# A change to a kernel

A Trainium2 kernel in raw Bass. Each change is traced through the code before it is run; then its result is given, and at the end why.

## The inputs

From the reference program:

~~~python
D_MODEL = 1024
BATCH = 1
SEQ = 1024
DEPTH = 2
DEC_BATCH = 8
DEC_SEQ = 16
PAST_LEN = 512
CHUNK = 64
N_MIXERS = 2
N_A = (DEPTH + 1) // 2
N_B = DEPTH // 2
A_HEADS = 16
A_KV_HEADS = 4
A_HEAD_DIM = D_MODEL // A_HEADS
A_GROUP = A_HEADS // A_KV_HEADS
IDX_HEADS = 8
IDX_DIM = 64
TOPK_MAX = 256
Q_BLOCK = 128
A_SPLITS = [A_HEADS * A_HEAD_DIM, A_KV_HEADS * A_HEAD_DIM, A_KV_HEADS * A_HEAD_DIM,
            IDX_HEADS * IDX_DIM, IDX_DIM, IDX_HEADS]
A_IN = sum(A_SPLITS)
GLA_HEADS = 4
GLA_DK = D_MODEL // 2 // GLA_HEADS
GLA_DV = D_MODEL // GLA_HEADS
GLA_RANK = 16
GLA_TAU = 16.0
GLA_CHUNK = 64
B_SPLITS = [GLA_HEADS * GLA_DK, GLA_HEADS * GLA_DK, GLA_HEADS * GLA_DV, D_MODEL, GLA_RANK]
B_IN = sum(B_SPLITS)
D_FF = 4 * D_MODEL
EPS = 1e-6
kernel_name = 'dsa_gla_streaming_encoder_step'
_drawn_inputs = setup_inputs
def setup_inputs(seed: int = 0) -> dict:
    key = jax.random.key(seed)
    ks = jax.random.split(key, 20)
    f32 = jnp.float32
    nrm = lambda k, shp, s: jax.random.normal(k, shp, f32) * s
    return {
        'x_prompt': nrm(ks[0], (BATCH, SEQ, D_MODEL), 1.0),
        'x_sample': nrm(ks[1], (DEC_BATCH, DEC_SEQ, D_MODEL), 1.0),
        'cache_k': nrm(ks[2], (N_A, DEC_BATCH, PAST_LEN, A_KV_HEADS, A_HEAD_DIM), 1.0),
        'cache_v': nrm(ks[3], (N_A, DEC_BATCH, PAST_LEN, A_KV_HEADS, A_HEAD_DIM), 1.0),
        'cache_kidx': nrm(ks[4], (N_A, DEC_BATCH, PAST_LEN, IDX_DIM), 1.0),
        'state_gla': nrm(ks[5], (N_B, DEC_BATCH, GLA_HEADS, GLA_DK, GLA_DV), 1.0),
        'norm_mix': 1.0 + nrm(ks[6], (DEPTH, D_MODEL), 0.01),
        'norm_ffn': 1.0 + nrm(ks[7], (DEPTH, D_MODEL), 0.01),
        'norm_final': 1.0 + nrm(ks[8], (D_MODEL,), 0.01),
        'a_w_in': nrm(ks[9], (N_A, D_MODEL, A_IN), D_MODEL ** -0.5),
        'a_w_o': nrm(ks[10], (N_A, A_HEADS * A_HEAD_DIM, D_MODEL), (A_HEADS * A_HEAD_DIM) ** -0.5),
        'b_w_in': nrm(ks[11], (N_B, D_MODEL, B_IN), D_MODEL ** -0.5),
        'b_w_a2': nrm(ks[12], (N_B, GLA_RANK, GLA_HEADS * GLA_DK), GLA_RANK ** -0.5),
        'b_b_a': nrm(ks[13], (N_B, GLA_HEADS * GLA_DK), 0.1),
        'b_norm': 1.0 + nrm(ks[14], (N_B, GLA_DV), 0.01),
        'b_w_o': nrm(ks[15], (N_B, GLA_HEADS * GLA_DV, D_MODEL), (GLA_HEADS * GLA_DV) ** -0.5),
        'ffn_w_up': nrm(ks[16], (DEPTH, D_MODEL, D_FF), D_MODEL ** -0.5),
        'ffn_w_down': nrm(ks[17], (DEPTH, D_FF, D_MODEL), D_FF ** -0.5),
    }
def setup_inputs(seed=0):
    import zlib
    import numpy as np
    out = dict(_drawn_inputs(seed))
    spreads = {}
    factors = {}
    for name, (base, spread) in spreads.items():
        noise = np.random.default_rng([zlib.crc32(name.encode()), seed]).standard_normal(out[name].shape)
        drawn = base * np.exp(spread * noise) if base else spread * noise
        out[name] = __import__('jax').numpy.asarray(drawn.astype(out[name].dtype))
    for name, factor in factors.items():
        out[name] = (out[name] * factor).astype(out[name].dtype)
    return out
~~~

## The kernel

This version passes the check below. Parts that the changes do not touch are left out, as marked.

~~~python
from contextlib import ExitStack
import numpy as np
import concourse.bass as bass
from concourse import mybir
F32 = mybir.dt.float32
F32R = mybir.dt.float32r
U32 = mybir.dt.uint32
ACT = mybir.ActivationFunctionType
ALU = mybir.AluOpType
AX = mybir.AxisListType
P = 128
D = 1024
KB = D // P
SEQ, DEC_B, DEC_T, PAST = 1024, 8, 16, 512
NT_P = SEQ // P
NT = NT_P + 1
TOK = NT * P
# ... lines 18 to 20 left out
HEADS, KVH, HD = 16, 4, 64
IH, ID = 8, 64
TOPK_P, TOPK_S = 256, (PAST + DEC_T) // 4
CHUNK = 64
A_IN = HEADS * HD + 2 * KVH * HD + IH * ID + ID + IH
GH, DK, DV, RANK = 4, 128, 256, 16
# ... lines 27 to 29 left out
CW = 256
# ... lines 31 to 36 left out
def bc(ap, n):
    return ap.rearrange("(a n) -> a n", a=1).broadcast_to([P, n])
class Block:
# ... lines 40 to 49 left out
    def sb(self, name, shape, dt=F32):
        return self.ctx.enter_context(self.nc.sbuf_tensor(f"{self.name}_{name}", shape, dt))
    def ps(self, name, shape, dt=F32):
        return self.ctx.enter_context(self.nc.psum_tensor(f"{self.name}_{name}", shape, dt))
    def sem(self, name):
        self.sems.append(self.nc.alloc_semaphore(f"{self.name}_{name}"))
        return self.sems[-1]
class Shared:
    def __init__(self, nc, ctx, name, ident, weights=True):
        def sb(what, shape, dt=F32):
            return ctx.enter_context(nc.sbuf_tensor(f"{name}_{what}", shape, dt))
        self.ident, self.sb = ident, sb
        self.xhi, self.xlo = sb("xT_hi", [P, KB, TOK], F32R), sb("xT_lo", [P, KB, TOK], F32R)
# ... lines 63 to 65 left out
        sb = self.sb
        self.raw = sb("w_raw", [P, 2, KB, CW])
        self.whi, self.wlo = sb("w_hi", [P, 2, KB, CW], F32R), sb("w_lo", [P, 2, KB, CW], F32R)
class TokenStage:
    XS = 4
    def __init__(self, b, sh, tag="", src_dram=None, src_sb=None, ready=None, gamma=None, y=None):
# ... lines 72 to 77 left out
        if y is None:
            self.psT = b.ps(tag + "psT", [P, 2, 512])
# ... lines 80 to 117 left out
    def act_hi(self, e, t):
        for half in range(2):
            e.wait_ge(self.t_done, 2 * t + half + 1)
            e.activation(self.sh.xhi[:, 4 * half:4 * half + 4, t * P:(t + 1) * P],
                         self.psT[:, half, :].rearrange("p (k c) -> p k c", k=4), ACT.Copy).then_inc(self.hi_done, 1)
# ... lines 123 to 147 left out
    def dve_lo(self, e, t):
        for half in range(2):
            e.wait_ge(self.hi_done, 2 * t + half + 1)
            cols = slice(t * P, (t + 1) * P)
            e.tensor_tensor(self.sh.xlo[:, 4 * half:4 * half + 4, cols],
                            self.psT[:, half, :].rearrange("p (k c) -> p k c", k=4),
                            self.sh.xhi[:, 4 * half:4 * half + 4, cols].bitcast(F32), ALU.subtract).then_inc(self.lo_done, 1)
    def pe_transpose(self, e, t):
# ... lines 156 to 160 left out
        for half in range(2):
            if t >= 1:
                e.wait_ge(self.lo_done, 2 * t + half - 1)
            for k in range(4):
                kk = 4 * half + k
                mm = e.transpose(self.psT[:, half, k * P:(k + 1) * P], src[:, kk * P:(kk + 1) * P], self.sh.ident[:, :])
# ... lines 167 to 176 left out
class Gemm:
    NB = 4
    def __init__(self, b, sh, chunks, preset, slot0=0, h=None, residual=None, next_w=None):
# ... lines 180 to 195 left out
        for ci, c in enumerate(chunks):
# ... lines 197 to 207 left out
        for x, u in enumerate(u for u in units if u["op"] == "silu"):
# ... lines 209 to 233 left out
    def act_w_hi(self, act, ci):
# ... lines 235 to 240 left out
        act.activation(self.sh.whi[:, self.slot(ci), :, 0:M], self.sh.raw[:, self.slot(ci), :, 0:M], ACT.Copy).then_inc(self.whi_done, 1)
# ... lines 242 to 248 left out
    def sp_load_res(self, sp, u):
        if self.residual is not None:
            if u["i"] >= self.NB:
                sp.wait_ge(self.unit_out, u["i"] - self.NB + 1)
            c0 = u["c"] * CW
            sp.dma_start(self.res[:, u["i"] % self.NB, :], self.residual(u["t"])[:, c0:c0 + CW])\
# ... lines 255 to 298 left out
    def act_evacuate(self, act, u):
# ... lines 300 to 302 left out
        act.activation(self.stage[0:m, s, 0:n], self.acc[0:m, s, 0:n], ACT.Copy, scale=scale).then_inc(self.unit_out, 1)
# ... lines 304 to 309 left out
    def dve_evacuate(self, dve, u):
# ... lines 311 to 313 left out
        if u["op"] == "resid":
            cols = self.h[:, u["t"], u["c"] * CW:u["c"] * CW + n]
            if self.residual is not None:
                dve.wait_ge(self.res_in[s], 16 * (i // self.NB + 1))
                dve.tensor_tensor(cols, src, self.res[:, s, 0:n], ALU.add).then_inc(self.unit_out, 1)
            else:
                dve.tensor_tensor(cols, src, cols, ALU.add).then_inc(self.unit_out, 1)
# ... lines 321 to 460 left out
def mlp_phase(nc, name, sh, h, w_up, w_down, next_gamma, next_w=None, y=None):
# ... lines 462 to 465 left out
    with Block(nc, name) as b:
# ... lines 467 to 469 left out
        hid_hi, hid_lo = b.sb("hid_hi", [P, FB, TOK], F32R), b.sb("hid_lo", [P, FB, TOK], F32R)
# ... lines 471 to 489 left out
        with nc.Block() as block:
# ... lines 491 to 499 left out
            def _(act):
                act.dma_start(up_raw, up_src(1)).then_inc(up_in, 16)
                def body(i, first, last):
# ... lines 503 to 505 left out
                    act.activation(dn_hi, dn_raw, ACT.Copy).then_inc(dn_hi_done, 1)
# ... lines 507 to 518 left out
                    act.activation(up_hi, up_raw, ACT.Copy).then_inc(up_hi_done, 1)
# ... lines 520 to 552 left out
            def _(pe):
                w_up_s, w_dn_s = (up_hi, up_lo), (dn_hi, dn_lo)
                x_s, hid_s = (sh.xhi, sh.xlo), (hid_hi, hid_lo)
                def body(i, first, last):
# ... lines 557 to 571 left out
                    for v in range(DU):
                        t, half = v // 2, v % 2
# ... lines 574 to 578 left out
                        for k in range(FB):
                            for a, c in TERMS:
                                mm = pe.matmul(dn_acc[:, v % 3, :], hid_s[c][:, k, t * P:(t + 1) * P],
                                               w_dn_s[a][:, k, half * 512:(half + 1) * 512],
# ... lines 583 to 585 left out
                        if last and y is None and half == 1 and t >= 2:
# ... lines 587 to 592 left out
            def _(dve):
                def body(i, first, last):
# ... lines 595 to 604 left out
                    for v in range(DU):
                        t, half = v // 2, v % 2
                        cols = h[:, t, half * 512:(half + 1) * 512]
                        dve.wait_ge(dn_done, i * DU + (v + 1))
                        dve.tensor_tensor(cols, dn_acc[:, v % 3, :], cols, ALU.add).then_inc(added, 1)
                        if last and half == 1:
# ... lines 611 to 621 left out
NUMBER = {t: x for x, t in enumerate(CHOICE)}
# ... lines 623 to 648 left out
def project_and_score_phase(nc, name, sh, chunks, preset, slot0, qiT, wt, ki_out, score):
    with Block(nc, name) as b:
# ... lines 651 to 653 left out
        ki_hi, ki_lo = b.sb("ki_hi", [P, SEQ], F32R), b.sb("ki_lo", [P, SEQ], F32R)
# ... lines 655 to 657 left out
        rl = b.sb("relu", [P, RR, SEQ])
# ... lines 659 to 662 left out
        w_done, turned, ki_hi_done, ki_lo_done = b.sem("w_done"), b.sem("turned"), b.sem("ki_hi_done"), b.sem("ki_lo_done")
# ... lines 664 to 684 left out
        with nc.Block() as block:
            @block.sync
            def _(sp):
# ... lines 688 to 699 left out
                sp.dma_start(w_raw[:, :, :], wt[0:SEQ, :].rearrange("(t p) c -> p t c", p=P)).then_inc(w_loaded, 16)
# ... lines 701 to 734 left out
            def _(pe):
                pe.wait_ge(ki_loaded, 32)
                for r in range(2):
                    for c in range(4):
                        mm = pe.transpose(slot[:, r, 0, c * P:(c + 1) * P],
                                          kiin[:, 4 * r + c, :, :].rearrange("p r d -> p (r d)"), sh.ident[:, :])
                    mm.then_inc(turned, 1)
                pe.wait_ge(ki_lo_done, 2)
                n = 0
                for kind, t, ih in plan:
                    if kind == "unit":
                        gm.pe_unit(pe, t)
                    elif kind == "index":
# ... lines 748 to 751 left out
                        L = (t + 1) * P
                        k = 1 if L <= 512 else 2
                        for j in range(k):
                            cols = slice(j * L // k, (j + 1) * L // k)
                            for x, keys in enumerate((ki_hi, ki_lo)):
                                mm = pe.matmul(slot[:, n % 2, j, 0:L // k], q_split[:, NUMBER[t] % 2, ih, :], keys[:, cols],
# ... lines 758 to 761 left out
            def _(act):
                def q_hi(x):
# ... lines 764 to 766 left out
                    act.activation(q_split[:, x % 2, :, :], q_in[:, x % 2, :, :], ACT.Copy).then_inc(q_hi_done, 1)
                for r in range(2):
                    act.wait_ge(turned, r + 1)
                    act.activation(ki_hi[:, r * 512:(r + 1) * 512], slot[:, r, 0, :], ACT.Copy).then_inc(ki_hi_done, 1)
# ... lines 771 to 776 left out
                for kind, t, ih in plan:
# ... lines 778 to 781 left out
                    elif kind == "index":
                        L = (t + 1) * P
# ... lines 784 to 792 left out
            def _(dve):
                dve.wait_ge(w_loaded, 16)
                dve.tensor_scalar(w[:, :, :], w_raw[:, :, :], IH ** -0.5, None, ALU.mult).then_inc(w_done, 1)
                for r in range(2):
                    dve.wait_ge(ki_hi_done, r + 1)
                    cols = slice(r * 512, (r + 1) * 512)
                    dve.tensor_tensor(ki_lo[:, cols], slot[:, r, 0, :], ki_hi[:, cols].bitcast(F32), ALU.subtract)\
# ... lines 800 to 821 left out
def attention_phase(nc, name, ident, qT, k_out, v_out, score, cache_k, cache_v, k_new, v_new, s_bias, o, begun):
    SAMPLE = NT_P
    ORDER = [SAMPLE, 7, 6, 5, 4, 1, 3, 0, 2]
    PROMPT = [t for t in ORDER if t != SAMPLE]
    GH4 = HEADS // KVH
    PAIRS, PB, L_S = KVH // 2, PAST // P, PAST + DEC_T
    assert DEC_B * PAIRS == HEADS
    SR = 3
    N = NT * HEADS
    tile_at = lambda n: ORDER[n // HEADS]
    start_of = {t: HEADS * i for i, t in enumerate(ORDER)}
# ... lines 833 to 847 stand in the diff
    STORES = lambda t: PAIRS * 2 * GH4 if t == SAMPLE else 1
    def stored_before(i):
        return 16 * sum(STORES(ORDER[j]) for j in range(i % 2, i, 2))
    left = [t for t in CHOICE for _ in range(ROUNDS - begun.get(t, 0))]
    late = [t for t in CHOICE if t in left]
    rounds_at, slack = [], 0.0
    for n in range(N):
        t = tile_at(n)
        slack += 2.2 if t == SAMPLE else 0.33 * (t + 1) - 0.25
        now = []
        while left and len(now) < 4 and n < start_of[left[0]] and (
                slack > 0 or left.count(left[0]) > 3 * (start_of[left[0]] - 1 - n)):
            slack -= 0.27 * (left[0] + 1) + 0.1
            now.append(left.pop(0))
        rounds_at.append(now)
# ... lines 863 to 874 stand in the diff
        open_ = b.sb("open", [P, T0, T0 * P])
        LR = 4
        lg = b.sb("logits", [P, LR, SEQ])
        probs_T = b.sb("probs_T", [P, 2, SEQ])
        nm = b.sb("neg_max", [P, 4])
        den, rden = b.sb("den", [P, 4, GH4]), b.sb("rden", [P, 2, GH4])
        ot = b.sb("o_tile", [P, 2, D])
        slot = b.ps("slot", [P, 2, 2, 512])
        psT = b.ps("psT", [P, 2, 512])
        pv = b.ps("pv", [P, 2, GH4, P])
        k_loaded, v_loaded, new_in = b.sem("k_loaded"), b.sem("v_loaded"), b.sem("new_in")
        q_loaded = [b.sem("q_loaded0"), b.sem("q_loaded1")]
# ... lines 887 to 893 stand in the diff
        rden_done, o_done = b.sem("rden_done"), b.sem("o_done")
        o_stored = [b.sem("o_stored0"), b.sem("o_stored1")]
        with nc.Block() as block:
            @block.sync
            def _(sp):
                def load_q(x):
                    t = PROMPT[x]
                    if x >= 2:
                        sp.wait_ge(q_hi_done, x - 1)
                        sp.wait_ge(q_lo_done, x - 1)
                    for r in range(2):
                        sp.dma_start(q_in[r * HD:(r + 1) * HD, x % 2, :, :],
                                     qT[:, t * P:(t + 1) * P].rearrange("(h d) n -> d h n", d=HD))\
                            .then_inc(q_loaded[x % 2], 16)
                def load_stream(s):
                    last = start_of[SAMPLE] + (s - SR + 1) * PAIRS - 1
                    if s >= SR:
                        sp.wait_ge(turned, key_bank[last] + 1)
                    sp.dma_start(ck[:, s % SR, :, :], cache_k[s].rearrange("(k p) c -> p k c", p=P)).then_inc(ck_in[s % SR], 16)
# ... lines 913 to 930 stand in the diff
                load_q(1)
                for s in range(SR, DEC_B):
                    load_stream(s)
                for i, t in enumerate(ORDER):
                    if t != SAMPLE and prompt_no[t] + 2 < NT_P:
                        load_q(prompt_no[t] + 2)
                    sp.wait_ge(o_done, outs(KVH * (i + 1)))
                    if t != SAMPLE:
                        sp.dma_start(o[t * P:(t + 1) * P, :], ot[:, i % 2, :]).then_inc(o_stored[i % 2], 16)
                        continue
                    rows = o[SEQ:TOK, :].rearrange("(s t) (a c) -> a t s c", t=DEC_T, a=PAIRS)
                    for r in range(2):
                        for g in range(GH4):
                            p0, c0 = r * HD + g * DEC_T, (r * GH4 + g) * HD
                            tile = ot[p0:p0 + DEC_T, i % 2, :].rearrange("p (s a d) -> p s a d", a=PAIRS, d=HD)
                            for a in range(PAIRS):
                                sp.dma_start(rows[a][:, :, c0:c0 + HD], tile[:, :, a, :]).then_inc(o_stored[i % 2], 16)
# ... lines 948 to 950 left out
            def _(pool):
                pool.memset(q_s[:, :, :, :], 0.0).then_inc(qs_zero, 1)
                pool.memset(open_[:, :, :], 0.0).then_inc(opened, 1)
                pool.wait_ge(opened, 1)
                for t in range(T0):
                    pool.memset(open_[0:CHUNK, t, (t + 1) * P - CHUNK:(t + 1) * P], NEG).then_inc(opened, 1)
                pool.wait_ge(opened, 1 + T0)
                for x in range(NT_P):
                    pool.wait_ge(q_hi_done, x + 1)
                    pool.tensor_tensor(q_split[HD:P, x % 2, :, :], q_in[HD:P, x % 2, :, :],
# ... lines 961 to 985 stand in the diff
                                          ident[:, :])
                    mm.then_inc(turned, 1)
                def logits(n):
                    t, L, hd = tile_at(n), length(n), n % HEADS
                    if n >= 2:
                        pe.wait_ge(masked, n - 1)
# ... lines 992 to 997 stand in the diff
                            mm = pe.matmul(slot[:, n % 2, j, c0:c0 + rhs.shape[1]], q_s[:, pair, s, :], rhs,
                                           start=True, stop=True)
                    else:
# ... lines 1001 to 1006 stand in the diff
                                mm = pe.matmul(slot[:, n % 2, j, 0:L // k], q_split[:, x % 2, hd, :],
                                               keys[:, hd // GH4, cols], start=(y == 0), stop=(y == 1))
                    mm.then_inc(qk_done, 1)
# ... lines 1010 to 1017 stand in the diff
                        mm.then_inc(turned, 1)
                def values(n):
                    t, dst = tile_at(n), pv[:, n // GH4 % 2, n % GH4, :]
                    pe.wait_ge(turned_out, bank_of[n][-1] + 1)
                    if n >= 2 * GH4 and n % GH4 == 0:
                        pe.wait_ge(o_done, outs(n // GH4 - 1))
# ... lines 1024 to 1029 stand in the diff
                        mm = pe.matmul(dst, probs_T[0:DEC_T, n % 2, PAST:PAST + P], nv[:, s, pair * P:(pair + 1) * P],
                                       start=False, stop=True)
                    else:
                        pair = n % HEADS // (2 * GH4)
                        if n == start_of[PROMPT[0]]:
                            pe.wait_ge(v_loaded, 16)
                        for j in range(t + 1):
                            mm = pe.matmul(dst, probs_T[:, n % 2, j * P:(j + 1) * P],
                                           vin[:, j, pair * P:(pair + 1) * P], start=(j == 0), stop=(j == t))
                    mm.then_inc(pv_done, 1)
                for n in range(-1, N + 3):
                    if n + 1 in key_bank:
# ... lines 1042 to 1047 stand in the diff
                        values(n - 3)
            @block.scalar
            def _(act):
                def q_hi(x):
                    act.wait_ge(q_loaded[x % 2], 32 * (x // 2 + 1))
# ... lines 1053 to 1065 stand in the diff
                    if n >= 2:
                        act.wait_ge(qk_done, n - 1)
                    act.activation(ckT[:, n % 2, :], psT[:, i % 2, :], ACT.Copy).then_inc(turned_out, 1)
                def turn_out(n):
                    for x, i in enumerate(bank_of[n]):
                        act.wait_ge(turned, i + 1)
                        if n >= 2:
                            act.wait_ge(pv_done, n - 1)
                        c0, c1 = 4 * x * P, min(4 * (x + 1) * P, length(n))
                        rows = P if (c1 - c0) % P == 0 else c1 - c0
                        cols = max(c1 - c0, P)
                        act.activation(probs_T[0:rows, n % 2, c0:c0 + cols], psT[0:rows, i % 2, 0:cols], ACT.Copy)\
                            .then_inc(turned_out, 1)
# ... lines 1079 to 1086 stand in the diff
                    if 0 <= n < N:
                        t, L = tile_at(n), length(n)
                        act.wait_ge(masked, n + 1)
                        if n >= 4 * GH4:
                            act.wait_ge(rden_done, n // GH4 - 3)
                        x = lg[:, n % LR, 0:L]
                        act.activation(x, x, ACT.Exp, bias=nm[:, n % 4:n % 4 + 1], scale=-1.0,
                                       accum_out=den[:, n // GH4 % 4, n % GH4:n % GH4 + 1]).then_inc(exp_done, 1)
                        if n % HEADS == HEADS - 1 and t != SAMPLE and prompt_no[t] + 2 < NT_P:
# ... lines 1096 to 1114 stand in the diff
                    dve.wait_ge(exp_done, GH4 * (g + 1))
                    dve.reciprocal(rden[:, g % 2, :], den[:, g % 4, :]).then_inc(rden_done, 1)
                    dve.wait_ge(rden_done, g + 1)
                    dve.wait_ge(pv_done, GH4 * (g + 1))
                    if x == 0 and stored_before(i):
                        dve.wait_ge(o_stored[i % 2], stored_before(i))
                    dst = ot[:, i % 2, x * GH4 * HD:(x + 1) * GH4 * HD].rearrange("p (h d) -> p h d", d=HD)
                    by = rden[:, g % 2, :].unsqueeze(2).broadcast_to([P, GH4, HD])
                    if ORDER[i] == SAMPLE:
                        for r in range(2):
                            half = slice(r * HD, (r + 1) * HD)
                            dve.tensor_tensor(dst[half], pv[half, g % 2, :, half], by[half], ALU.mult).then_inc(o_done, 1)
                    else:
                        dve.tensor_tensor(dst, pv[:, g % 2, :, (x % 2) * HD:(x % 2 + 1) * HD], by, ALU.mult)\
                            .then_inc(o_done, 1)
                for n in range(N + 4):
                    if n < N:
                        t, L = tile_at(n), length(n)
                        dve.wait_ge(qk_done, n + 1)
                        if n == start_of[t] and t < T0:
                            dve.wait_ge(opened, 1 + T0)
                        if n == start_of[t] and t in late:
                            dve.wait_ge(ch.bias_done, late.index(t) + 1)
                        if n >= LR:
                            dve.wait_ge(turned, bank_of[n - LR][-1] + 1)
                            dve.wait_ge(exp_done, n - LR + 1)
                        bias = s_bias[:, stream(n)[0], :] if t == SAMPLE else open_[:, t, 0:L] if t < T0 else ch.scores(t)
# ... lines 1142 to 1147 stand in the diff
                        finish(n // GH4 - 1)
def sample_choice_phase(nc, name, ident, qiT, wt, cache_ki, ki_new, same_frame, bias):
    L = PAST + DEC_T
    PB = PAST // P
    with Block(nc, name) as b:
        frame_of, rows_of = b.sb("frame_of", [P, DEC_B, P]), b.sb("rows_of", [P, DEC_B, P])
        qi = b.sb("qi", [ID, DEC_B, IH, DEC_T])
        w_raw, w = b.sb("w_raw", [P, DEC_B]), b.sb("w", [P, DEC_B])
        cki = b.sb("cki", [P, DEC_B, PB, ID])
# ... lines 1157 to 1162 left out
        psT, psN = b.ps("psT", [P, 2, 512]), b.ps("psN", [P, 512])
        ki_in, idx_in, w_in, rows_in, w_done = b.sem("ki_in"), b.sem("idx_in"), b.sem("w_in"), b.sem("rows_in"), b.sem("w_done")
        turned, turned_out = b.sem("turned"), b.sem("turned_out")
# ... lines 1166 to 1171 left out
        with nc.Block() as block:
            @block.sync
            def _(sp):
# ... lines 1175 to 1177 left out
                for hh in range(IH):
                    sp.dma_start(qi[:, :, hh, :],
                                 qiT[hh * ID:(hh + 1) * ID, SEQ:TOK].rearrange("d (b t) -> d b t", t=DEC_T)).then_inc(idx_in, 16)
                for hh in range(IH):
                    sp.dma_start(w_raw[hh * DEC_T:(hh + 1) * DEC_T, :],
                                 wt[SEQ:TOK, hh:hh + 1].rearrange("(b t) a -> t (b a)", t=DEC_T),
# ... lines 1184 to 1190 left out
            def _(pe):
                pe.wait_ge(ki_in, 16 * (1 + DEC_B))
                pe.transpose(psN[0:ID, 0:P], nki[:, :], ident[:, :]).then_inc(turned, 1)
                def turn_ki(s):
                    if s >= 2:
                        pe.wait_ge(turned_out, s)
                    for k in range(PB):
                        mm = pe.transpose(psT[0:ID, s % 2, k * P:(k + 1) * P], cki[:, s, k, :], ident[:, :])
                    mm.then_inc(turned, 1)
                def add_scores(s):
# ... lines 1201 to 1204 left out
                    pe.matmul(slot[:, 1, 1, 0:DEC_T], sel[:, s % 2, :], rl[:, s % 2, PAST:L],
                              start=(s == 0), stop=(s == DEC_B - 1)).then_inc(summed, 1)
                turn_ki(0)
                for s in range(DEC_B):
# ... lines 1209 to 1212 left out
                    pe.wait_ge(turned_out, s + 2)
# ... lines 1214 to 1217 left out
                    pe.matmul(slot[:, 0, 1, 0:DEC_T], lhs, nkiT[:, s * DEC_T:(s + 1) * DEC_T], start=True, stop=True)\
# ... lines 1219 to 1232 left out
            def _(act):
                act.wait_ge(turned, 1)
                act.activation(nkiT[:, :], psN[0:ID, 0:P], ACT.Copy).then_inc(turned_out, 1)
                def ki_out(s):
                    act.wait_ge(turned, s + 2)
                    if s >= 2:
                        act.wait_ge(qi_done, s - 1)
                    act.activation(ckiT[:, s % 2, :], psT[0:ID, s % 2, :], ACT.Copy).then_inc(turned_out, 1)
# ... lines 1241 to 1248 left out
                for s in range(DEC_B):
                    act.wait_ge(spread, s + 1)
                    act.activation(bias[:, s, :].rearrange("p (j n) -> p j n", j=2), both(slot[:, s % 2, :, :]),
                                   ACT.Copy).then_inc(spread_out, 1)
# ... lines 1253 to 1274 left out
def same_frame_table():
    m = np.zeros((2, P, DEC_B, P), np.float32)
    for s in range(DEC_B):
        for x in range(P // DEC_T):
            for f in range(DEC_T):
                m[0, x * DEC_T + f, s, s * DEC_T + f] = 1.0
                m[1, s * DEC_T + f, s, x * DEC_T + f] = 1.0
    return m
def project_and_level_phase(nc, name, sh, chunks, slot0, qT, kT, aT, w_a2, b_a, masks, starts, ends, A_d, qe_d, kdT_d):
# ... lines 1284 to 1286 left out
    with Block(nc, name) as b:
# ... lines 1288 to 1310 left out
        def levels_of(t):
            return [i for i, w in enumerate(LEVELS) if t < NT_P or 2 * w <= DEC_T]
        level_list = [(t, i) for t in range(NT) for i in levels_of(t)]
        product_list = [(t, i) for t in range(NT) for i in [NL] + levels_of(t)]
        lev_no = {x: n for n, x in enumerate(level_list)}
        g_no = {x: m for m, x in enumerate(product_list)}
# ... lines 1317 to 1330 left out
        for t in range(NT):
            for x, i in enumerate([NL] + levels_of(t)):
# ... lines 1333 to 1346 left out
            step("turned", t), step("store", t)
# ... lines 1348 to 1351 left out
        with nc.Block() as block:
            @block.sync
            def _(sp):
                def load(t):
                    i, cols = t % 2, slice(t * P, (t + 1) * P)
                    if t >= 2:
                        sp.wait_ge(z_done, t - 1)
                    sp.dma_start(a[0:RANK, i, :], aT[:, cols]).then_inc(in_a[i], 16)
# ... lines 1360 to 1364 left out
                    sp.dma_start(q[:, i, :, :], qT[:, cols].rearrange("(h p) n -> p h n", p=P)).then_inc(in_qk[i], 16)
                    sp.dma_start(k[:, i, :, :], kT[:, cols].rearrange("(h p) n -> p h n", p=P)).then_inc(in_qk[i], 16)
# ... lines 1367 to 1371 left out
                sp.dma_start(start[:, :, :], starts.rearrange("(a r) n -> a r n", a=1).broadcast_to([P, 2, HW])).then_inc(const_in, 16)
                sp.dma_start(mask[:, :, :], masks.rearrange("l s t -> s l t")).then_inc(const_in, 16)
                load(1)
                for kind, x, *_ in plan:
# ... lines 1376 to 1379 left out
                    elif kind == "store":
                        i, rows = x % 2, slice(x * P, (x + 1) * P)
# ... lines 1382 to 1427 left out
            def _(pe):
                for kind, t, *more in plan:
# ... lines 1430 to 1442 left out
                    elif kind == "product":
# ... lines 1444 to 1450 left out
                        for hd in range(GH):
                            cols = slice(hd * P, (hd + 1) * P)
                            if i == NL:
                                lhs, rhs = k[:, t % 2, hd, :], q[:, t % 2, hd, :]
                            else:
                                lhs = rhs = X[:, lev_no[t, i] % XR, cols]
                            mm = pe.matmul(G[:, m % 2, cols], lhs, rhs, start=True, stop=True)
                        mm.then_inc(g_done, 1)
                    elif kind == "turn":
# ... lines 1460 to 1462 left out
                        for hd in range(GH):
                            cols = slice(hd * P, (hd + 1) * P)
                            mm = pe.transpose(tp[:, cols], kd[:, cols], sh.ident[:, :])
                        mm.then_inc(kd_turned, 1)
            @block.scalar
            def _(act):
                gm.act_w_hi(act, 1)
                for kind, t, *_ in plan:
# ... lines 1471 to 1493 left out
                    elif kind == "from_start":
# ... lines 1495 to 1498 left out
                        w = P if t < NT_P else DEC_T
# ... lines 1500 to 1506 left out
                    elif kind == "turned":
# ... lines 1508 to 1510 left out
                        act.activation(kdT[:, t % 2, :], tp[:, :], ACT.Copy).then_inc(kdT_done, 1)
            @block.vector
            def _(dve):
                dve.wait_ge(const_in, 16 * 2)
                for kind, t, *more in plan:
# ... lines 1516 to 1526 left out
                    elif kind == "dist":
# ... lines 1528 to 1534 left out
                        ref = bs[:, :, 0, w - 1:w].broadcast_to([P, HW // (2 * w), w])
                        dve.tensor_tensor(ds[:, :, 0, :], ref, bs[:, :, 0, :], ALU.subtract).then_inc(dist_done, 1)
                        dve.tensor_tensor(ds[:, :, 1, :], bs[:, :, 1, :], ref, ALU.subtract).then_inc(dist_done, 1)
                    elif kind == "product":
                        i, m = more[0], g_no[t, more[0]]
                        dve.wait_ge(g_done, m + 1)
                        mk = mask[:, i, :].unsqueeze(1).broadcast_to([P, GH, P])
# ... lines 1542 to 1549 left out
                    elif kind == "to_end":
                        if t >= 1:
                            dve.wait_ge(eend_done, t)
                        w = P if t < NT_P else DEC_T
                        bs = bcum[:, t % 2, :].rearrange("p (n w) -> p n w", w=w)
                        ref = bs[:, :, w - 1:w].broadcast_to([P, HW // w, w])
                        dve.tensor_tensor(d_end[:, :].rearrange("p (n w) -> p n w", w=w), ref, bs, ALU.subtract)\
                            .then_inc(dend_done, 1)
def state_phase(nc, name, sh, A_d, qe_d, kdT_d, v, g, ends, b_norm, state, stream_of, prompt_state, sample_state):
    HW = GH * P
    R = 3
    with Block(nc, name) as b:
# ... lines 1562 to 1571 left out
        mhalf_done, qs_zero = b.sem("mhalf_done"), b.sem("qs_zero")
# ... lines 1573 to 1575 left out
        qs_done, kds_done = b.sem("qs_done"), b.sem("kds_done")
# ... lines 1577 to 1580 left out
        with nc.Block() as block:
            @block.sync
            def _(sp):
                def load(t):
                    i, rw = t % R, slice(t * P, (t + 1) * P)
# ... lines 1586 to 1612 left out
            def _(pool):
                pool.memset(mhalf[:, :], -0.5).then_inc(mhalf_done, 1)
                pool.wait_ge(mhalf_done, 1)
                def gates(t):
# ... lines 1617 to 1623 left out
                    pool.tensor_tensor(x, x, bn[:, :].unsqueeze(1).broadcast_to([P, GH, DV]), ALU.mult)\
                        .then_inc(gate_done, 1)
                gates(0)
                for t in range(NT):
# ... lines 1628 to 1635 left out
                    if t == 1:
                        pool.memset(qe_s[:, :, :, :], 0.0).then_inc(qs_zero, 1)
                    if t == NT_P - 2:
                        pool.wait_ge(qs_zero, 1)
                        pool.wait_ge(att_in[NT_P % R], 48 * (NT_P // R + 1))
                        for s in range(DEC_B):
                            cols = slice(s * DEC_T, (s + 1) * DEC_T)
                            src = qe[:, NT_P % R, :].rearrange("p (h n) -> p h n", h=GH)
                            pool.tensor_copy(qe_s[:, s, :, cols], src[:, :, cols]).then_inc(qs_done, 1)
            @block.tensor
            def _(pe):
# ... lines 1647 to 1656 left out
                for t in range(NT):
# ... lines 1658 to 1661 left out
                    else:
                        pe.wait_ge(qs_done, DEC_B)
# ... lines 1664 to 1667 left out
                    for hd in range(GH):
                        cols, vs = slice(hd * P, (hd + 1) * P), vt[:, t % R, hd * DV:(hd + 1) * DV]
                        mm = pe.matmul(op[:, t % 2, hd, :], A[:, t % R, cols], vs, start=True, stop=(t == 0))
                        if 1 <= t < NT_P:
                            if hd == 0:
                                pe.wait_ge(S_done, GH * t)
                            mm = pe.matmul(op[:, t % 2, hd, :], qe[:, t % R, cols], S[:, (t - 1) % 2, hd, :],
# ... lines 1675 to 1711 left out
            def _(dve):
# ... lines 1713 to 1725 left out
                def post(t):
# ... lines 1727 to 1730 left out
                    for hd in range(GH):
                        cols = slice(hd * DV, (hd + 1) * DV)
                        dve.scalar_tensor_tensor(og[:, t % 2, cols], op[:, t % 2, hd, :], rstd[:, t % 2, hd:hd + 1],
                                                 gate[:, t % 2, cols], ALU.mult, ALU.mult).then_inc(og_done, 1)
# ... lines 1735 to 1769 left out
def scan_starts():
    c = np.arange(GH * P)
    return np.stack([c % P != 0, c % DEC_T != 0]).astype(np.float32)
def stream_rows():
    return (np.arange(P)[:, None] // DEC_T == np.arange(DEC_B)[None, :]).astype(np.float32)
def encoder(nc, x_prompt, x_sample, cache_k, cache_v, cache_kidx, state_gla, norm_mix, norm_ffn, norm_final,
# ... lines 1776 to 1787 left out
    def dram(name, rows, cols):
        return nc.dram_tensor(name, (rows, cols), F32, kind="Internal").ap()
    qT, qiT, wt, o = dram("qT", D, TOK), dram("qiT", IH * ID, TOK), dram("wt", TOK, IH), dram("o", TOK, D)
    gq, gk, ga = dram("gq", GH * DK, TOK), dram("gk", GH * DK, TOK), dram("ga", RANK, TOK)
    gv, gg, hd = dram("gv", TOK, D), dram("gg", TOK, D), dram("hd", TOK, D)
    A_d, qe_d, kdT_d = dram("A", TOK, GH * P), dram("qe", TOK, GH * P), dram("kdT", TOK, GH * P)
    def either(p, s):
        return lambda t: p[t * P:(t + 1) * P, :] if t < NT_P else s[:, :]
    def to_T(dst, r0, cols=CW):
        return lambda u: [(dst[r0 + u["j"]:r0 + u["j"] + u["m"], u["g"] * GW:(u["g"] + 1) * GW],
                           lambda s, m=u["m"]: s[0:m, :])]
    def to_N(tile, c0=0, n=CW, s0=0):
        return lambda u: [(tile(u["t"])[:, c0:c0 + n], lambda s: s[:, s0:s0 + n])]
    def both(f, g):
        return lambda u: f(u) + g(u)
    def chunk(w, c0, n, form, op, out):
        return dict(w=w[:, c0:c0 + n], form=form, op=op, out=out)
    with ExitStack() as ctx:
        ident = ctx.enter_context(nc.sbuf_tensor("ident", [P, P], F32))
        ident_in = ctx.enter_context(nc.semaphore("ident_in"))
        with nc.Block() as block:
            @block.sync
            def _(sp):
                sp.dma_start(ident[:, :], ident_table).then_inc(ident_in, 16)
                sp.wait_ge(ident_in, 16)
        tile_of = lambda d: (lambda t: d[t * P:(t + 1) * P, :])
        QW, KW, IW = HEADS * HD, KVH * HD, IH * ID
# ... lines 1815 to 1821 left out
        rest += [chunk(w0, c, CW, "T", HD ** -0.5, to_T(qT, c)) for c in range(0, QW, CW)]
        with ExitStack() as scope:
            score = scope.enter_context(nc.sbuf_tensor("score", [P, SCORE_AT[NT_P]], F32))
            s_bias = scope.enter_context(nc.sbuf_tensor("s_bias", [P, DEC_B, PAST + DEC_T], F32))
            with ExitStack() as inner:
                sh = Shared(nc, inner, "proj0", ident)
                gemm_phase(nc, "proj0a", sh, first, src_dram=either(xp, xs), gamma=norm_mix[0], next_w=rest[0]["w"])
                sample_choice_phase(nc, "schoice", ident, qiT, wt, cache_kidx[0], ki_s, same_frame, s_bias)
                begun = project_and_score_phase(nc, "proj0b", sh, rest, True, len(first) % 2, qiT, wt, ki_p, score)
            attention_phase(nc, "att", ident, qT, k_p, v_p, score, c_k, c_v, k_s, v_s, s_bias, o, begun)
# ... lines 1832 to 1839 left out
        with ExitStack() as scope:
            sh = Shared(nc, scope, "mid", ident)
# ... lines 1842 to 1851 left out
        sh = Shared(nc, ctx, "end", ident, weights=False)
# ... lines 1853 to 1861 left out
OUTPUTS = [(1, SEQ, D), (DEC_B, DEC_T, D), (1, 1, SEQ, KVH, HD), (1, 1, SEQ, KVH, HD), (1, 1, SEQ, ID),
           (1, 1, GH, DK, DV), (1, DEC_B, DEC_T, KVH, HD), (1, DEC_B, DEC_T, KVH, HD), (1, DEC_B, DEC_T, ID),
           (1, DEC_B, GH, DK, DV)]
def kernel(**inputs):
# ... lines 1866 to 1869 left out
    arrays |= {"ident": np.eye(P, dtype=np.float32), "same_frame": same_frame_table(), "level_masks": level_masks(),
               "scan_starts": scan_starts(), "stream_rows": stream_rows()}
    feed = {f"in_{name}": a for name, a in arrays.items()}
    args = [nc.dram_tensor(name, a.shape, mybir.dt.from_np(a.dtype), kind="ExternalInput").ap()
            for name, a in feed.items()]
    args += [nc.dram_tensor(f"out_{i}", shape, F32, kind="ExternalOutput").ap() for i, shape in enumerate(OUTPUTS)]
# ... lines 1876 to 1878 left out
~~~

## The check

Each version is built for the chip and then run in the instruction-level simulator with its race detector on. The run must end, and the outputs must be finite and agree with the reference within bounds. A version can fail by a data race, a semaphore race, a deadlock, NaN or inf, wrong values, a read of memory that it has not written, or a refusal by the build. The simulator fills memory that was never written with NaN and refuses most reads of bytes that still belong to an earlier tile.

## Change 1, to the kernel above

~~~diff
--- before.py
+++ after.py
@@ -833,15 +833,20 @@
     prompt_no = {t: i for i, t in enumerate(PROMPT)}
     length = lambda n: L_S if tile_at(n) == SAMPLE else (tile_at(n) + 1) * P
     stream = lambda n: ((n - start_of[SAMPLE]) // PAIRS, n % PAIRS)
-    key_bank, bank_of, banks = {}, {}, 0
+    PREP = {n: r for r, n in enumerate((1, 3, 5, 7, 9, 11, 13, 14))}
+    key_bank, prep_bank, bank_of, banks = {}, {}, {}, 1
     for n in range(-1, N + 2):
         if n + 1 < N and tile_at(n + 1) == SAMPLE:
             key_bank[n + 1] = banks
+            banks += 1
+        if n in PREP:
+            prep_bank[PREP[n]] = banks
             banks += 1
         if n >= 2:
             nb = -(-length(n - 2) // (4 * P))
             bank_of[n - 2] = list(range(banks, banks + nb))
             banks += nb
+    prep_at = {i: r for r, i in prep_bank.items()}
     def outs(g):
         first = start_of[SAMPLE] // GH4
         return g + max(0, min(g - first, HEADS // GH4))
@@ -863,12 +868,11 @@
     assert not left
     with Block(nc, name) as b:
         ch = Choice(b, score, begun)
-        kin = b.sb("k_in", [P, NT_P, KVH, HD])
-        twice = b.sb("k_twice", [P, 2, KVH, 2, HD])
+        twice = b.sb("k_twice", [P, NT_P, KVH, 2, HD])
         vin = b.sb("v_in", [P, NT_P, KVH * HD])
         k_hi, k_lo = b.sb("k_hi", [P, KVH, SEQ], F32R), b.sb("k_lo", [P, KVH, SEQ], F32R)
         q_in, q_split = b.sb("q_in", [P, 2, HEADS, P]), b.sb("q_split", [P, 2, HEADS, P], F32R)
-        q_s = b.sb("q_streams", [P, PAIRS, DEC_B, P])
+        q_s, q_new = b.sb("q_streams", [P, PAIRS, DEC_B, P]), b.sb("q_new", [P, PAIRS, GH4, P])
         ck, cv = b.sb("cached_k", [P, SR, PB, KVH * HD]), b.sb("cached_v", [P, SR, PB, KVH * HD])
         nk, nkT = b.sb("new_k", [P, KVH * HD]), b.sb("new_kT", [P, PAIRS, P])
         nv, ckT = b.sb("new_v", [DEC_T, DEC_B, KVH * HD]), b.sb("cached_kT", [P, 2, PAST])
@@ -887,7 +891,7 @@
         qs_zero, qs_in = b.sem("qs_zero"), b.sem("qs_in")
         ck_in, cv_in = ([b.sem(f"{what}_in{i}") for i in range(SR)] for what in ("ck", "cv"))
         q_hi_done, q_lo_done = b.sem("q_hi_done"), b.sem("q_lo_done")
-        k_doubled, k_turned, k_hi_done, k_lo_done = b.sem("k_doubled"), b.sem("k_turned"), b.sem("k_hi_done"), b.sem("k_lo_done")
+        qs_done, k_lo_done = b.sem("qs_done"), b.sem("k_lo_done")
         opened = b.sem("opened")
         qk_done, masked, exp_done = b.sem("qk_done"), b.sem("masked"), b.sem("exp_done")
         turned, turned_out, pv_done = b.sem("turned"), b.sem("turned_out"), b.sem("pv_done")
@@ -913,18 +917,17 @@
                     if s >= SR:
                         sp.wait_ge(pv_done, last + 1)
                     sp.dma_start(cv[:, s % SR, :, :], cache_v[s].rearrange("(k p) c -> p k c", p=P)).then_inc(cv_in[s % SR], 16)
-                sp.dma_start(kin[:, :, :, :].rearrange("p t v d -> p t (v d)"), k_out.rearrange("(t p) c -> p t c", p=P))\
-                    .then_inc(k_loaded, 16)
                 sp.dma_start(nk[:, :], k_new).then_inc(new_in, 16)
+                for v in range(KVH):
+                    sp.dma_start(q_new[(v % 2) * HD:(v % 2 + 1) * HD, v // 2, :, :],
+                                 qT[v * GH4 * HD:(v + 1) * GH4 * HD, SEQ:TOK].rearrange("(g d) n -> d g n", d=HD))\
+                        .then_inc(qs_in, 16)
+                load_stream(0)
                 sp.dma_start(nv[:, :, :], v_new.rearrange("(b t) c -> t b c", t=DEC_T)).then_inc(new_in, 16)
-                load_stream(0)
-                sp.wait_ge(qs_zero, 1)
-                for v in range(KVH):
-                    for g in range(GH4):
-                        r0, c0 = (v * GH4 + g) * HD, (v % 2) * HD + g * DEC_T
-                        sp.dma_start(q_s[(v % 2) * HD:(v % 2 + 1) * HD, v // 2, :, c0:c0 + DEC_T],
-                                     qT[r0:r0 + HD, SEQ:TOK].rearrange("d (b t) -> d b t", t=DEC_T)).then_inc(qs_in, 16)
                 load_stream(1)
+                for t in range(NT_P):
+                    for r in range(2):
+                        sp.dma_start(twice[:, t, :, r, :], k_out[t * P:(t + 1) * P, :].rearrange("p (v d) -> p v d", d=HD))                            .then_inc(k_loaded, 16)
                 load_q(0)
                 load_stream(2)
                 sp.dma_start(vin[:, :, :], v_out.rearrange("(t p) c -> p t c", p=P)).then_inc(v_loaded, 16)
@@ -961,25 +964,26 @@
                                        q_split[HD:P, x % 2, :, :].bitcast(F32), ALU.subtract).then_inc(q_lo_done, 1)
             @block.tensor
             def _(pe):
-                for r in range(NT_P):
-                    pe.wait_ge(k_doubled, r + 1)
-                    if r >= 2:
-                        pe.wait_ge(k_lo_done, r - 1)
-                    for v in range(KVH):
-                        mm = pe.transpose(psT[:, r % 2, v * P:(v + 1) * P],
-                                          twice[:, r % 2, v, :, :].rearrange("p r d -> p (r d)"), ident[:, :])
-                    mm.then_inc(k_turned, 1)
-                pe.wait_ge(new_in, 32)
-                pe.wait_ge(k_lo_done, NT_P)
+                def bank_free(i):
+                    if i >= 2:
+                        pe.wait_ge(turned_out, i - 1)
+                        if i - 2 in prep_at:
+                            pe.wait_ge(k_lo_done, prep_at[i - 2] + 1)
+                pe.wait_ge(new_in, 16)
                 for pair in range(PAIRS):
                     mm = pe.transpose(psT[:, 0, pair * P:(pair + 1) * P], nk[:, pair * P:(pair + 1) * P], ident[:, :])
-                mm.then_inc(k_turned, 1)
-                pe.wait_ge(k_hi_done, NT_P + 1)
-                pe.wait_ge(qs_in, 16 * HEADS)
+                mm.then_inc(turned, 1)
+                def turn_prompt_keys(r):
+                    i = prep_bank[r]
+                    bank_free(i)
+                    if r == 0:
+                        pe.wait_ge(k_loaded, 32 * NT_P)
+                    for v in range(KVH):
+                        mm = pe.transpose(psT[:, i % 2, v * P:(v + 1) * P], twice[:, r, v, :, :].rearrange("p r d -> p (r d)"), ident[:, :])
+                    mm.then_inc(turned, 1)
                 def turn_keys(n):
                     (s, pair), i = stream(n), key_bank[n]
-                    if i >= 2:
-                        pe.wait_ge(turned_out, i - 1)
+                    bank_free(i)
                     pe.wait_ge(ck_in[s % SR], 16 * (s // SR + 1))
                     for k in range(PB):
                         mm = pe.transpose(psT[:, i % 2, k * P:(k + 1) * P], ck[:, s % SR, k, pair * P:(pair + 1) * P],
@@ -992,6 +996,8 @@
                     if t == SAMPLE:
                         s, pair = stream(n)
                         pe.wait_ge(turned_out, key_bank[n] + 1)
+                        if n == 0:
+                            pe.wait_ge(qs_done, 2 * PAIRS)
                         H = L // 2
                         for j, c0, rhs in ((0, 0, ckT[:, n % 2, 0:H]), (1, 0, ckT[:, n % 2, H:PAST]),
                                            (1, PAST - H, nkT[:, pair, s * DEC_T:(s + 1) * DEC_T])):
@@ -1001,6 +1007,8 @@
                         x, k = prompt_no[t], 1 if L <= 512 else 2
                         if hd == 0:
                             pe.wait_ge(q_lo_done, x + 1)
+                        if n == start_of[PROMPT[0]]:
+                            pe.wait_ge(k_lo_done, NT_P)
                         for j in range(k):
                             cols = slice(j * L // k, (j + 1) * L // k)
                             for y, keys in enumerate((k_hi, k_lo)):
@@ -1010,8 +1018,7 @@
                 def turn(n):
                     pe.wait_ge(exp_done, n + 1)
                     for x, i in enumerate(bank_of[n]):
-                        if i >= 2:
-                            pe.wait_ge(turned_out, i - 1)
+                        bank_free(i)
                         for j, c0 in enumerate(range(4 * x * P, min(4 * (x + 1) * P, length(n)), P)):
                             w = min(P, length(n) - c0)
                             mm = pe.transpose(psT[0:w, i % 2, j * P:(j + 1) * P], lg[:, n % LR, c0:c0 + w], ident[:, :])
@@ -1024,6 +1031,8 @@
                     if t == SAMPLE:
                         s, pair = stream(n)
                         pe.wait_ge(cv_in[s % SR], 16 * (s // SR + 1))
+                        if n == 0:
+                            pe.wait_ge(new_in, 32)
                         for k in range(PB):
                             pe.matmul(dst, probs_T[:, n % 2, k * P:(k + 1) * P],
                                       cv[:, s % SR, k, pair * P:(pair + 1) * P], start=(k == 0), stop=False)
@@ -1042,6 +1051,8 @@
                         turn_keys(n + 1)
                     if 0 <= n < N:
                         logits(n)
+                    if n in PREP:
+                        turn_prompt_keys(PREP[n])
                     if 2 <= n < N + 2:
                         turn(n - 2)
                     if n >= 3:
@@ -1053,13 +1064,22 @@
                     if x >= 2:
                         act.wait_ge(qk_done, start_of[PROMPT[x - 2]] + HEADS)
                     act.activation(q_split[:, x % 2, :, :], q_in[:, x % 2, :, :], ACT.Copy).then_inc(q_hi_done, 1)
-                for r in range(NT_P):
-                    act.wait_ge(k_turned, r + 1)
-                    act.activation(k_hi[:, :, r * P:(r + 1) * P], psT[:, r % 2, :].rearrange("p (v n) -> p v n", v=KVH),
-                                   ACT.Copy).then_inc(k_hi_done, 1)
-                act.wait_ge(k_turned, NT_P + 1)
+                act.wait_ge(turned, 1)
                 act.activation(nkT[:, :, :], psT[:, 0, 0:PAIRS * P].rearrange("p (a n) -> p a n", n=P), ACT.Copy)\
-                    .then_inc(k_hi_done, 1)
+                    .then_inc(turned_out, 1)
+                act.wait_ge(qs_in, 16 * KVH)
+                act.wait_ge(qs_zero, 1)
+                for r in range(2):
+                    for pair in range(PAIRS):
+                        half = slice(r * HD, (r + 1) * HD)
+                        act.activation(q_s[half, pair, :, half].rearrange("p b (g t) -> p g b t", t=DEC_T),
+                                       q_new[half, pair, :, :].rearrange("p g (b t) -> p g b t", t=DEC_T), ACT.Copy)\
+                            .then_inc(qs_done, 1)
+                def prompt_keys_hi(r):
+                    i = prep_bank[r]
+                    act.wait_ge(turned, i + 1)
+                    act.activation(k_hi[:, :, r * P:(r + 1) * P], psT[:, i % 2, :].rearrange("p (v n) -> p v n", v=KVH),
+                                   ACT.Copy).then_inc(turned_out, 1)
                 def keys_out(n):
                     i = key_bank[n]
                     act.wait_ge(turned, i + 1)
@@ -1079,8 +1099,11 @@
                 for n in range(-1, N + 2):
                     if n + 1 in key_bank:
                         keys_out(n + 1)
-                    if n == 1:
+                    if n in PREP:
+                        prompt_keys_hi(PREP[n])
+                    if n == 9:
                         q_hi(0)
+                    if n == 11:
                         q_hi(1)
                     if n >= 2:
                         turn_out(n - 2)
@@ -1096,19 +1119,10 @@
                             q_hi(prompt_no[t] + 2)
             @block.vector
             def _(dve):
-                def double(r):
-                    if r >= 2:
-                        dve.wait_ge(k_turned, r - 1)
-                    dve.tensor_copy(twice[:, r % 2, :, :, :], kin[:, r, :, :].unsqueeze(2).broadcast_to([P, KVH, 2, HD]))\
-                        .then_inc(k_doubled, 1)
-                dve.wait_ge(k_loaded, 16)
-                double(0)
-                for r in range(NT_P):
-                    if r + 1 < NT_P:
-                        double(r + 1)
-                    dve.wait_ge(k_hi_done, r + 1)
-                    cols = slice(r * P, (r + 1) * P)
-                    dve.tensor_tensor(k_lo[:, :, cols], psT[:, r % 2, :].rearrange("p (v n) -> p v n", v=KVH),
+                def prompt_keys_lo(r):
+                    i, cols = prep_bank[r], slice(r * P, (r + 1) * P)
+                    dve.wait_ge(turned_out, i + 1)
+                    dve.tensor_tensor(k_lo[:, :, cols], psT[:, i % 2, :].rearrange("p (v n) -> p v n", v=KVH),
                                       k_hi[:, :, cols].bitcast(F32), ALU.subtract).then_inc(k_lo_done, 1)
                 def finish(g):
                     i, x = g // KVH, g % KVH
@@ -1142,6 +1156,8 @@
                         dve.tensor_tensor_reduce(pieces(lg[:, n % LR, 0:L], L), pieces(slot[:, n % 2, :, :], L),
                                                  pieces(bias, L), -1.0, -FILL, ALU.add, ALU.min,
                                                  nm[:, n % 4:n % 4 + 1]).then_inc(masked, 1)
+                        if n in PREP:
+                            prompt_keys_lo(PREP[n])
                         for tt in rounds_at[n]:
                             ch.dve_round(dve, tt)
                     if n >= GH4 and n % GH4 == GH4 - 1:
~~~

### Trace

1. The hunks in order.
- Bank numbering: `banks` starts at 1, and `PREP` puts eight prompt-key banks at n = 1, 3, 5, 7, 9, 11, 13, 14. `prep_bank` and `prep_at` are new.
- Buffers: `kin` goes, `twice` becomes [P,8,4,2,64], and `q_new` [P,2,4,128] is new.
- Semaphores: `k_doubled`, `k_turned` and `k_hi_done` go; `qs_done` comes.
- SP: `nk`, four `q_new` loads on `qs_in`, stream 0, `nv`, stream 1, then 16 `twice` loads on `k_loaded`.
- PE: the prologue shrinks to the `nk` transposes behind `new_in` 16. `bank_free` and `turn_prompt_keys` are new, as are waits on `qs_done`, `k_lo_done` and `new_in` 32.
- ACT: `nkT` copy on `turned_out`, four copies into `q_s`, `prompt_keys_hi`, and `q_hi(0)` and `q_hi(1)` at n = 9 and 11.
- DVE: `double` goes and `prompt_keys_lo` enters the main loop.

2. Bank numbers, by hand. Bank 0 is the `nk` transpose.
- n=-1: key 1. n=0: key 2. n=1: key 3, prep 4.
- n=2: key 5, `bank_of[0]` = 6,7 (528 columns need two banks).
- n=3: key 8, prep 9, turn 10,11. n=4: 12, 13, 14.
- n=9: 29, prep 30, turn 31,32. n=13: key 43, prep 44, turn 45,46.
- n=14: key 47, prep 48, turn 49,50. n=15 has only a turn.

PE issues keys, prep, turn in that order; ACT evacuates in the same order. `turned` and `turned_out` each reach i+1 for bank i, with the `nk` pair supplying the first count. The numbering agrees.

3. Can a prep bank be overwritten before DVE subtracts? Bank 4 is read by ACT, then by DVE after `dve.wait_ge(turned_out, i + 1)`, that is 5. Its reuser is bank 6, whose `bank_free(6)` waits `turned_out` 5 and `k_lo_done` 1. Bank 9 is reused by bank 11, which waits `k_lo_done` 2; bank 48 by bank 50, which waits 8. ACT and DVE never share a half of `psT` here, since DVE waits for ACT's read to end and PE writes that half only after DVE. Closed by `pe.wait_ge(k_lo_done, prep_at[i - 2] + 1)`.

4. Does that wait close a cycle? At n=3 PE issues `logits(3)` and prep 9, then turn(1) stalls at bank 11 for `k_lo_done` 2. DVE needs `qk_done` 4 (already issued), finishes mask 3, and waits `turned_out` 10. ACT at n=3 needs `turned` 9 and `qk_done` 3 for `keys_out(4)`, then `turned` 10; all are issued earlier on PE. At n=7, `prompt_keys_lo(3)` precedes `finish(0)`, so it does not need the later values. At n=14, mask 14 needs turn(10), issued at n=12. The `finish(1)` at n=11 needs `pv_done` 8, whose `values(7)` PE issues at n=10. No cycle among printed waits; the body of `ch.dve_round` is left out but is not altered.

5. New query path. `q_new[(v%2)*64.., v//2]` takes rows v*256 to v*256+255 as `d g n`: shape [64,4,128] on both sides. Four DMAs give `qs_in` 64, and `act.wait_ge(qs_in, 16 * KVH)` asks for all 64. The copy target `q_s[half, pair, :, half]` is [64,8,64], regrouped to g,b,t with g*16+t inside the half, the old layout `c0 = (v % 2) * HD + g * DEC_T`. Input and output are SBUF, on the same partitions, with three free dims. Pool's zeroing is ordered by `qs_zero` 1. PE waits `qs_done` 4, and two halves times two pairs make four. Closed.

6. Prompt keys. Each DMA writes [128,4,64] into `twice[:, t, :, r, :]`; 16 DMAs give 256, equal to `32 * NT_P`. At r=0 PE waits for the whole total, so shared increments cannot mislead it. The transposed rows are `(r d)`, both copies, as `k_hi` needs. The first prompt `logits(16)` waits `k_lo_done` 8, and each lo follows its hi. `q_hi(0)` at n=9 and `q_hi(1)` at n=11 precede n=16; their loads have no wait that depends on them, and `q_lo_done` guards PE. Closed.

7. Order of `nkT`: PE waits `new_in`, transposes `nk` into half 0 and increments `turned`; ACT waits 1. Bank 2 waits `turned_out` 1. `logits(0)` waits `turned_out` 2, which covers `nkT`. The remaining question is who supplies `new_in`.

8. SP issues `sp.dma_start(nk[:, :], k_new).then_inc(new_in, 16)`, four `q_new` loads, two DMAs of stream 0, then `sp.dma_start(nv[:, :, :], ...).then_inc(new_in, 16)`. No wait stands between: `load_stream(0)` has waits only for `s >= SR`. Both are therefore in flight on one semaphore. PE now has `pe.wait_ge(new_in, 16)`, where the old code waited 32, the total. Is value 16 only reachable by `nk`? The Trainium skill (DMA: Bandwidth & Descriptors) says an increment of 16 is made of separate parts from up to 16 engines, completion is not FIFO per issuing engine, and two in-flight DMAs sharing a semaphore can fill each other's count. `nk` has 128 partitions and `nv` 16, so both can spread over 16 engines. A count of 16 can be, for example, 15 parts of `nk` and 1 of `nv`. The transposes of `nk` may then read unlanded partitions.

9. Does anything else order `nv` after `nk`? The six DMAs between them use `qs_in`, `ck_in[0]` and `cv_in[0]`, and SP waits on none of them. The later `pe.wait_ge(new_in, 32)` in `values(0)` protects `nv` only, long after `nk` was read. The suspicion stands: a wait that different increments can meet. It is a static property of the program, so it does not depend on the actual timing.

10. SBUF space. Growth: `twice` 4,096 to 16,384, `kin` minus 8,192, `q_new` 4,096, net 8,192 bytes. Printed attention buffers:
- six of 16,384 (`twice`, `k_hi`, `k_lo`, `q_in`, `q_split`, `lg`) = 98,304
- five of 8,192 (`vin`, `q_s`, `nv`, `probs_T`, `ot`) = 40,960
- `ck`, `cv` 24,576; `q_new`, `ckT` 8,192; `nk`, `nkT` 2,048
- `nm` 16, `den` 64, `rden` 32
- `ident` 512, `s_bias` 16,896

These make 191,600. `open_`, `score` and the buffers of `Choice` rest on left-out lines. If `T0` were 2 and `score` held tiles 2 to 7, 2,048 and 16,896 would bring 210,544 against about 212,992. The total cannot be formed, so a refusal remains possible but unshown.

11. Weighing. Banks, key preparation and the query copies close. The one fault shown by printed lines is `pe.wait_ge(new_in, 16)` over two unordered DMA increments on `new_in`; it is met at the first PE instruction of the phase. Stale `nk` bytes would be its consequence, while the ambiguous wait exists on every schedule. Space is the lesser risk. The forecast is a semaphore race.

Verdict before the run: it fails with a semaphore race (chance of passing: 9 in 100).

### Result

The version failed with a semaphore race.

~~~text
SemaphoreRace: SP (I-3615) increments semaphore 106:att_new_in from 16 to 32 and is not ordered after PE (I-3747)'s wait for it >= 16, which can be met by SP (I-3608) (incremented it to 16) and also by this update: on hardware the wait may pass after either.
~~~

## Trying a fix

Step 8 found this: semaphore 106 `att_new_in` is raised to 16 by SP I-3608 (`nk`) and to 32 by I-3615 (`nv`), unordered after PE I-3747's `new_in` 16 wait. Giving `nv` its own semaphore keeps the early transpose without holding SP.

~~~diff
--- before.py
+++ after.py
@@ -888,4 +888,5 @@
         pv = b.ps("pv", [P, 2, GH4, P])
         k_loaded, v_loaded, new_in = b.sem("k_loaded"), b.sem("v_loaded"), b.sem("new_in")
+        new_v_in = b.sem("new_v_in")
         q_loaded = [b.sem("q_loaded0"), b.sem("q_loaded1")]
         qs_zero, qs_in = b.sem("qs_zero"), b.sem("qs_in")
@@ -924,5 +925,5 @@
                         .then_inc(qs_in, 16)
                 load_stream(0)
-                sp.dma_start(nv[:, :, :], v_new.rearrange("(b t) c -> t b c", t=DEC_T)).then_inc(new_in, 16)
+                sp.dma_start(nv[:, :, :], v_new.rearrange("(b t) c -> t b c", t=DEC_T)).then_inc(new_v_in, 16)
                 load_stream(1)
                 for t in range(NT_P):
@@ -1033,5 +1034,5 @@
                         pe.wait_ge(cv_in[s % SR], 16 * (s // SR + 1))
                         if n == 0:
-                            pe.wait_ge(new_in, 32)
+                            pe.wait_ge(new_v_in, 16)
                         for k in range(PB):
                             pe.matmul(dst, probs_T[:, n % 2, k * P:(k + 1) * P],
~~~

Each semaphore now receives one increment of 16, and each PE wait asks for all of it, so neither load can stand in for the other. The block drops three semaphores and now adds two, and no buffer grows. `qs_in` and `k_loaded` are awaited at their totals, 64 and 256. The bank order closed in the trace. A fault hidden behind this early wait, perhaps in left-out lines, is the remaining risk, and a small one. Chance of passing: 91 in 100.

The patched version passed the check.

The run confirms that one semaphore per load ends the race and that no second fault lay behind it in the simulator; the patched version was not run on a chip. The patch cures the fault and gives up nothing of the change: the `nk` transposes still need only their own load. Restoring `pe.wait_ge(new_in, 32)` in the prologue would also order the reads, but would hold them for `nv`.

## Why change 1 failed

Rule: a wait for part of a semaphore's total proves a given DMA only if the increments it does not count are ordered after the wait or after those it counts. The base is the skill's DMA page, as in step 8. Before the change, PE's wait for 32, the total of both loads, protected `nk`.

By that page a chip could be harmed too, with PE transposing partitions of `nk` that had not landed. Not run.

The trace in hindsight. Step 8 decided it, by setting the lowered wait against the two increments on `new_in`; step 9 closed the escape by finding no SP wait on the six DMAs between. Both hold. The recount gives the same bank numbers up to 49,50 at n=14, `qs_in` 64, `k_loaded` 256, net growth 8,192 bytes and the sum 191,600.

Step 10 rested partly on left-out lines, with a guess for `T0` and `score`. The build went through, which settles its doubt about space. Step 4 left the body of `ch.dve_round` unseen. The patched version keeps the bank numbering, `bank_free` waits and query copies, so those closures agree with its pass in the simulator.

To carry over. When a change leaves a wait on a DMA semaphore asking for only a part of its total, by a lowered wait or by an added increment, list every DMA that increments that semaphore and check that each one the wait does not count is ordered after the wait, or after the increments it counts; otherwise order it so, wait for the total, or give it its own semaphore.
